# A change to a kernel

A Trainium2 kernel in Tile. Each change is traced through the code before it is run; then its result is given, and at the end why.

## The inputs

From the reference program:

~~~python
D_MODEL = 1024
BATCH = 1
SEQ = 256
DEPTH = 2
PLE_DIM = 256
D_FF = 2752
M_HEADS = 4
M_HEAD_DIM = 256
M_WIDTH = M_HEADS * M_HEAD_DIM
M_CHUNK = 64
CONV_K = 4
A_Q_HEADS = 16
A_KV_HEADS = 4
A_HEAD_DIM = 64
A_GROUP = A_Q_HEADS // A_KV_HEADS
A_WIDTH = A_Q_HEADS * A_HEAD_DIM
A_KV_WIDTH = A_KV_HEADS * A_HEAD_DIM
WINDOW = 128
A_BLOCK = 128
EPS = 1e-6
N_IN = 4 * M_WIDTH + 2 * M_HEADS + A_WIDTH + 2 * A_KV_WIDTH + 2 * D_MODEL
kernel_name = "hybrid_mlstm_swa_macaron_ple"
_drawn_inputs = setup_inputs
def setup_inputs(seed: int = 0) -> dict:
    key = jax.random.key(seed)
    ks = jax.random.split(key, 32)
    def w(k, fan_in, fan_out, scale=1.0):
        return jax.random.normal(k, (DEPTH, fan_in, fan_out), jnp.float32) * (scale * fan_in ** -0.5)
    def gain(k, n):
        return 1.0 + 0.05 * jax.random.normal(k, (DEPTH, n), jnp.float32)
    f_bias = jnp.linspace(3.0, 6.0, M_HEADS, dtype=jnp.float32)[None, :] + 0.1 * jax.random.normal(ks[10], (DEPTH, M_HEADS), jnp.float32)
    return {
        "x": jax.random.normal(ks[0], (BATCH, SEQ, D_MODEL), jnp.float32),
        "p": jax.random.normal(ks[1], (DEPTH, BATCH, SEQ, PLE_DIM), jnp.float32),
        "ffn1_norm": gain(ks[2], D_MODEL),
        "ffn1_w_gate": w(ks[3], D_MODEL, D_FF),
        "ffn1_w_up": w(ks[4], D_MODEL, D_FF),
        "ffn1_w_down": w(ks[5], D_FF, D_MODEL, 0.5),
        "mix_norm": gain(ks[6], D_MODEL),
        "w_in": w(ks[7], D_MODEL, N_IN),
        "m_conv_w": jax.random.normal(ks[8], (DEPTH, CONV_K, 2 * M_WIDTH), jnp.float32) * (CONV_K ** -0.5),
        "m_conv_b": 0.02 * jax.random.normal(ks[9], (DEPTH, 2 * M_WIDTH), jnp.float32),
        "m_igate_b": 0.1 * jax.random.normal(ks[11], (DEPTH, M_HEADS), jnp.float32),
        "m_fgate_b": f_bias,
        "m_out_norm": gain(ks[12], M_WIDTH),
        "a_q_norm": gain(ks[13], A_HEAD_DIM),
        "a_k_norm": gain(ks[14], A_HEAD_DIM),
        "a_sinks": 0.5 * jax.random.normal(ks[15], (DEPTH, A_Q_HEADS), jnp.float32),
        "w_branch_m": w(ks[16], M_WIDTH, D_MODEL),
        "w_branch_a": w(ks[17], A_WIDTH, D_MODEL),
        "w_out": w(ks[18], D_MODEL, D_MODEL, 0.5),
        "ffn2_norm": gain(ks[19], D_MODEL),
        "ffn2_w_gate": w(ks[20], D_MODEL, D_FF),
        "ffn2_w_up": w(ks[21], D_MODEL, D_FF),
        "ffn2_w_down": w(ks[22], D_FF, D_MODEL, 0.5),
        "ple_norm": gain(ks[23], D_MODEL),
        "ple_gate_w": w(ks[24], D_MODEL, D_MODEL),
        "ple_proj_w": w(ks[25], PLE_DIM, D_MODEL, 0.5),
    }
def setup_inputs(seed=0):
    import zlib
    import numpy as np
    out = dict(_drawn_inputs(seed))
    spreads = {}
    factors = {'ffn1_norm': 3.786,
     'mix_norm': 3.174,
     'm_conv_b': 46.192,
     'm_igate_b': 200.0,
     'm_out_norm': 5.676,
     'a_q_norm': 8.0,
     'a_k_norm': 8.0,
     'a_sinks': 56.852,
     'ffn2_norm': 4.157,
     'ple_norm': 37.663}
    for name, (base, spread) in spreads.items():
        noise = np.random.default_rng([zlib.crc32(name.encode()), seed]).standard_normal(out[name].shape)
        drawn = base * np.exp(spread * noise) if base else spread * noise
        out[name] = __import__('jax').numpy.asarray(drawn.astype(out[name].dtype))
    for name, factor in factors.items():
        out[name] = (out[name] * factor).astype(out[name].dtype)
    return out
~~~

## The kernel

This version passes the check below.

~~~python
from contextlib import ExitStack
import concourse.bass as bass
import concourse.tile as tile
from concourse import mybir
from concourse.masks import make_identity
from concourse._compat import with_exitstack
F32 = mybir.dt.float32
F32R = mybir.dt.float32r
BF16 = mybir.dt.bfloat16
AF = mybir.ActivationFunctionType
ALU = mybir.AluOpType
AX = mybir.AxisListType
PSUM = bass.MemoryType.PSUM
P = 128
D = 1024
T = 256
NT = T // P
KT = D // P
DEPTH = 2
F = 2752
NB = 512
HU, QU = 2048, 1024
MH = 4
MD = 256
AQ, AKV, AG, AD = 16, 4, 4, 64
EPS = 1e-6
NEG = -1e30
LATE = 6
VW = MD + 2
SLOT = MH * VW
C_V, C_O, C_IF, C_AQ, C_AKV, C_GM, C_GA = 2048, 3072, 4096, 4104, 5128, 5640, 6664
class Trunk:
    def __init__(self, ctx, tc, a, out):
        self.tc, self.nc, self.a, self.out = tc, tc.nc, a, out
        pool = lambda name, bufs, **k: ctx.enter_context(tc.tile_pool(name=name, bufs=bufs, **k))
        self.const = pool("const", 1)
        self.rawp = pool("raw", 2)
        self.wp = pool("w", 9)
        self.slots = pool("slots", 17)
        self.tmp = pool("tmp", 4)
        self.gp = pool("g", 1)
        self.sc = pool("sc", 5)
        self.small = pool("small", 6)
        self.mmp = pool("mm", 5, space=PSUM)
        self.aux = pool("aux", 3, space=PSUM)
        self.n = 0
        self.jobs, self.bg = [], []
        self.consts()
    def name(self, base):
        self.n += 1
        return f"{base}{self.n}"
    def job(self, load, run, needs=()):
        self.jobs.append((load, run, needs))
    def drive(self):
        ready = self.jobs[0][0]()
        for i, (_, run, needs) in enumerate(self.jobs):
            loaded, ready = ready, None
            for chain in needs:
                self.finish(chain)
            for step, _ in enumerate(run(loaded)):
                if step == 1 and i + 1 < len(self.jobs):
                    ready = self.jobs[i + 1][0]()
                for chain in list(self.bg):
                    self.advance(chain)
            if ready is None and i + 1 < len(self.jobs):
                ready = self.jobs[i + 1][0]()
        for chain in list(self.bg):
            self.finish(chain)
    def advance(self, chain):
        if next(chain[0], self) is self and chain in self.bg:
            self.bg.remove(chain)
    def finish(self, chain):
        while chain in self.bg:
            self.advance(chain)
    def later(self, chain):
        self.bg.append([chain])
        return self.bg[-1]
    def defer(self, fn, *args, steps=1):
        def chain():
            for _ in range(steps):
                yield
            fn(*args)
        return self.later(chain())
    def slot(self, base, dtype=F32):
        return self.slots.tile([P, SLOT], dtype, tag="S", name=self.name(base))
    def temp(self, base, dtype=F32):
        return self.tmp.tile([P, D], dtype, tag="T", name=self.name(base))
    def scr(self, base, dtype=F32):
        return self.sc.tile([P, NB], dtype, tag="sc", name=self.name(base))
    def col(self, base, n=1):
        return self.small.tile([P, n], F32, tag=f"c{n}", name=self.name(base))
    def bank(self, base, dtype=F32):
        return self.mmp.tile([P, NB], dtype, tag="mm", name=self.name(base))
    def abank(self, base, dtype=F32):
        return self.aux.tile([P, NB], dtype, tag="aux", name=self.name(base))
    def consts(self):
        nc, c = self.nc, self.const
        self.ident = c.tile([P, P], F32, name="ident")
        make_identity(nc, self.ident)
        self.identb = c.tile([P, P], BF16, name="identb")
        nc.vector.tensor_copy(self.identb, self.ident)
        self.mhalf = c.tile([P, 32], F32, name="mhalf")
        nc.vector.memset(self.mhalf, -0.5)
        self.h = [c.tile([P, D], F32, name=f"h{t}") for t in range(NT)]
        self.ones = c.tile([MH, P], F32, name="ones")
        nc.vector.memset(self.ones, 1.0)
        def mask(out, base, step, channel):
            nc.gpsimd.memset(out, 0.0)
            nc.gpsimd.affine_select(out=out, in_=out, compare_op=ALU.is_ge, fill=NEG, base=base,
                                    pattern=[[step, P]], channel_multiplier=channel)
        self.mask_st = c.tile([P, P], BF16, name="mask_st")
        mask(self.mask_st, 0, 1, -1)
        self.band = c.tile([P, 2 * P], BF16, name="band")
        mask(self.band[:, :P], -1, 1, -1)
        mask(self.band[:, P:], 0, -1, 1)
    def stream(self, *srcs):
        nc = self.nc
        _, k, n = srcs[0].shape
        raw = self.rawp.tile([P, HU], F32, tag="raw", name=self.name("raw"))
        p0 = 0
        for src in srcs:
            p = src.shape[0]
            nc.sync.dma_start(raw[p0 : p0 + p, : k * n].rearrange("p (k n) -> p k n", k=k), src)
            p0 += p
        run = QU // n
        return [self.parts(raw, i * n, min(run, k - i), n) for i in range(0, k, run)]
    def parts(self, raw, c0, k, n, p=slice(0, P)):
        nc = self.nc
        wh = self.wp.tile([P, QU], F32R, tag="wh", name=self.name("wh"))[:, : k * n]
        wl = self.wp.tile([P, QU], F32R, tag="wl", name=self.name("wl"))[:, : k * n]
        src = raw[p, c0 : c0 + k * n]
        nc.scalar.copy(wh[p], src)
        nc.vector.tensor_tensor(wl[p], src, wh[p].bitcast(F32), op=ALU.subtract)
        return tuple(x.rearrange("p (k n) -> p k n", k=k) for x in (wh, wl))
    def unit(self, w, c0, n=NB):
        src = w[:, c0 : c0 + n].rearrange("(k p) n -> p k n", p=P)
        k = min(KT, HU // n)
        return self.numbered(sum((self.stream(src[:, i : i + k, :]) for i in range(0, KT, k)), []))
    def pair(self, w, c0):
        return [self.unit(w, c0), self.unit(w, c0 + NB)]
    @staticmethod
    def numbered(parts):
        k0, out = 0, []
        for wh, wl in parts:
            out.append((k0, wh, wl))
            k0 += wh.shape[1]
        return out
    def mm3(self, ps, xh, xl, wh, wl, start, stop):
        mm = self.nc.tensor.matmul
        mm(ps, xh, wh, start=start, stop=False)
        mm(ps, xh, wl, start=False, stop=False)
        mm(ps, xl, wh, start=False, stop=stop)
    def project(self, unit, xT, t, base):
        xh, xl = xT
        n = unit[0][1].shape[2]
        ps = self.bank(base)[:, :n]
        tok = slice(t * P, (t + 1) * P)
        for k0, wh, wl in unit:
            for k in range(wh.shape[1]):
                self.mm3(ps, xh(k0 + k, tok), xl(k0 + k, tok), wh[:, k, :], wl[:, k, :],
                         k0 + k == 0, k0 + k == KT - 1)
        return ps
    def projections(self, xT, base, use):
        def run(units):
            for t in range(NT):
                for n, unit in enumerate(units):
                    use(n, t, self.project(unit, xT, t, base))
                    yield
        return run
    def split(self, hi, lo, src):
        self.nc.scalar.copy(hi, src)
        self.nc.vector.tensor_tensor(lo, src, hi.bitcast(F32), op=ALU.subtract)
    def transposes(self, src, n):
        ps = self.abank("tp")
        for j in range(n):
            self.nc.tensor.transpose(ps[:, j * P : (j + 1) * P], src[:, j * P : (j + 1) * P], self.ident)
        return ps[:, : n * P].rearrange("p (j t) -> p j t", j=n)
    def to_T(self, src, xT, k0, t, n=4):
        ps = self.transposes(src, n)
        tok = slice(t * P, (t + 1) * P)
        self.split(xT[0](k0, tok, n), xT[1](k0, tok, n), ps)
    def new_T(self, base, nk=KT):
        def part():
            tiles = [self.slot(base, F32R)[:, : 4 * T].rearrange("p (k t) -> p k t", k=4) for _ in range(0, nk, 4)]
            return lambda k, tok=slice(0, T), n=None, p=slice(0, P): (
                tiles[k // 4][p, k % 4, tok] if n is None else tiles[k // 4][p, k % 4 : k % 4 + n, tok])
        return part(), part()
    def gain(self, vec):
        g = self.gp.tile([P, D], F32, tag="g", name=self.name("g"))
        self.nc.sync.dma_start(g, vec[None, :].to_broadcast([P, D]))
        return g
    def sumsq(self, t, n, ss):
        junk = self.scr("sq")
        self.nc.scalar.activation(junk, self.h[t][:, n * NB : (n + 1) * NB], AF.Square, scale=1.0 / 32.0,
                                  accum_out=ss[:, n : n + 1])
    def power(self, out, x):
        self.nc.gpsimd.tensor_tensor(out, x, self.mhalf[:, : x.shape[-1]], op=ALU.pow)
    def norm(self, t, ss, g, xT):
        nc = self.nc
        ms, r = self.col("ms"), self.col("r")
        nc.vector.scalar_tensor_tensor(ms, ss[:, 0:1], EPS, ss[:, 1:2], op0=ALU.add, op1=ALU.add)
        self.power(r, ms)
        for n in range(2):
            xn = self.scr("xn")
            s = slice(n * NB, (n + 1) * NB)
            nc.vector.scalar_tensor_tensor(xn, self.h[t][:, s], r, g[:, s], op0=ALU.mult, op1=ALU.mult)
            yield_to = self.defer(self.to_T, xn, xT, n * 4, t)
        return yield_to
    def sink(self, scale, following):
        nc, ssq, g = self.nc, {}, []
        def prepare():
            if following is not None:
                g.append(self.gain(following[0]))
        def then(n, t, y):
            hv = self.h[t][:, n * NB : (n + 1) * NB]
            nc.vector.scalar_tensor_tensor(hv, y, scale, hv, op0=ALU.mult, op1=ALU.add)
            if following is None:
                nc.sync.dma_start(self.out[0, t * P : (t + 1) * P, n * NB : (n + 1) * NB], hv)
                return
            if n == 0:
                ssq[t] = self.col("ss", 2)
            self.sumsq(t, n, ssq[t])
            if n == 1:
                self.norm(t, ssq[t], g[0], following[1])
        return prepare, then
    def ffn(self, xT, wg, wu, wd, sink):
        nc = self.nc
        prepare, then = sink
        nk = (F + P - 1) // P
        rest = F - (nk - 1) * P
        low = slice(P - rest, P)
        hT = self.new_T("hid", nk)
        def to_last(hid, k0, t):
            ps = self.abank("tp")
            nc.tensor.transpose(ps[:, :P], hid[:, :P], self.ident)
            nc.tensor.transpose(ps[:, P : 2 * P], hid[:, rest:], self.ident)
            tok = slice(t * P, (t + 1) * P)
            self.split(hT[0](k0, tok), hT[1](k0, tok), ps[:, :P])
            self.split(hT[0](k0 + 1, tok, p=low), hT[1](k0 + 1, tok, p=low), ps[low, P : 2 * P])
        def chunk(c0):
            n = min(NB, F - c0)
            def run(units):
                for t in range(NT):
                    pg = self.project(units[0], xT, t, "pg")
                    sg, hid = self.scr("sg")[:, :n], self.scr("hd")[:, :n]
                    nc.scalar.activation(sg, pg, AF.Silu)
                    yield
                    pu = self.project(units[1], xT, t, "pu")
                    nc.vector.tensor_tensor(hid, sg, pu, op=ALU.mult)
                    if n == NB:
                        self.defer(self.to_T, hid, hT, c0 // P, t)
                    else:
                        self.defer(to_last, hid, c0 // P, t)
                    yield
            self.job(lambda: [self.unit(wg, c0, n), self.unit(wu, c0, n)], run)
        for c0 in range(0, F, NB):
            chunk(c0)
        acc = {}
        def tile_mm(t, n, k, part):
            wh, wl = part
            if k == 0:
                acc[t, n] = self.bank("dn")
            q = slice(0, P) if k < nk - 1 else low
            tok, s = slice(t * P, (t + 1) * P), slice(n * NB, (n + 1) * NB)
            self.mm3(acc[t, n], hT[0](k, tok, p=q), hT[1](k, tok, p=q), wh[q, 0, s], wl[q, 0, s], k == 0, k == nk - 1)
        def rows(k0):
            if k0 + 2 < nk:
                return self.stream(wd[k0 * P : (k0 + 2) * P, :].rearrange("(k p) n -> p k n", p=P))
            raw = self.rawp.tile([P, HU], F32, tag="raw", name=self.name("raw"))
            nc.sync.dma_start(raw[:, :D], wd[k0 * P : (k0 + 1) * P, :])
            nc.sync.dma_start(raw[low, D:], wd[(k0 + 1) * P :, :])
            return [self.parts(raw, 0, 1, D), self.parts(raw, D, 1, D, low)]
        def early(k0):
            def run(parts):
                for i, part in enumerate(parts):
                    for t in range(NT):
                        for n in range(2):
                            tile_mm(t, n, k0 + i, part)
                    yield
            self.job(lambda: rows(k0), run)
        late = nk - LATE
        for k0 in range(0, late, 2):
            early(k0)
        def load():
            prepare()
            return sum((rows(k0) for k0 in range(late, nk, 2)), [])
        def run(parts):
            for t in range(NT):
                for n in range(2):
                    for i, part in enumerate(parts):
                        tile_mm(t, n, late + i, part)
                    then(n, t, acc[t, n])
                    yield
        self.job(load, run)
    def ple(self, l, xT, sink):
        nc, a = self.nc, self.a
        prepare, then = sink
        pT = self.new_T("pT", 2)
        def load():
            prepare()
            for t in range(NT):
                pt = self.scr("p")[:, :256]
                nc.sync.dma_start(pt, a["p"][l, 0, t * P : (t + 1) * P, :])
                self.to_T(pt, pT, 0, t, 2)
            wp = self.stream(a["ple_proj_w"][l].rearrange("(k p) n -> p k n", p=P))
            return wp, self.pair(a["ple_gate_w"][l], 0)
        def run(loaded):
            wp, units = loaded
            for t in range(NT):
                tok = slice(t * P, (t + 1) * P)
                pp = []
                for n in range(2):
                    s = slice(n * NB, (n + 1) * NB)
                    pp.append(self.bank("pp"))
                    for k in range(2):
                        self.mm3(pp[n], pT[0](k, tok), pT[1](k, tok), wp[k][0][:, 0, s], wp[k][1][:, 0, s],
                                 k == 0, k == 1)
                for n in range(2):
                    pg = self.project(units[n], xT, t, "pg")
                    sg = self.scr("sg")
                    nc.scalar.activation(sg, pg, AF.Sigmoid)
                    nc.vector.tensor_tensor(sg, sg, pp[n], op=ALU.mult)
                    then(n, t, sg)
                    yield
        self.job(load, run)
    def mix(self, l, xT, sink):
        nc, a = self.nc, self.a
        w_in = a["w_in"][l]
        prepare, then = sink
        half = lambda n: slice(n * NB, (n + 1) * NB)
        att, rec = Swa(self, l), Mlstm(self, l, xT)
        def first():
            self.per_feature(l)
            return self.pair(w_in, C_AQ)
        self.job(first, self.projections(xT, "q", att.queries))
        def keys(loaded):
            for t in range(NT):
                att.keys(t, self.project(loaded[0], xT, t, "kv"))
                yield
            chain.append(self.later(att.run()))
            rec.log_gates(loaded[1])
            yield
        chain = []
        self.job(lambda: (self.unit(w_in, C_AKV), rec.gate_weights(w_in)), keys)
        self.job(lambda: self.pair(w_in, C_V), self.projections(xT, "v", rec.values))
        ga, og, gm = [], rec.og, []
        def gate(c0, out, gain=None):
            g = []
            def load():
                out.extend(self.slot("gate") for _ in range(NT))
                if gain is not None:
                    g.append(self.gain(gain))
                return self.pair(w_in, c0)
            def use(n, t, ps):
                o = out[t][:, half(n)]
                nc.scalar.activation(o, ps, AF.Sigmoid)
                if g:
                    nc.vector.tensor_tensor(o, o, g[0][:, half(n)], op=ALU.mult)
            self.job(load, self.projections(xT, "gt", use))
        gate(C_GA, ga)
        gate(C_O, og, a["m_out_norm"][l])
        wa = a["w_branch_a"][l].rearrange("(b g j d) n -> g d b j n", b=2, g=2, j=4)
        def load_a():
            return [self.numbered(sum((self.stream(*[wa[g, :, b, :, half(n)] for g in range(2)]) for b in range(2)), []))
                    for n in range(2)]
        def use_a(n, t, ps):
            o = ga[t][:, half(n)]
            nc.vector.tensor_tensor(o, o, ps, op=ALU.mult)
        self.job(load_a, self.projections(att.haT, "ya", use_a), chain)
        for hp in range(MH // 2):
            for part in range(2):
                rec.qk_job(w_in, part, hp)
        gate(C_GM, gm)
        mT = self.new_T("mT")
        def use_m(n, t, ps):
            mg = self.scr("mg")
            nc.vector.tensor_tensor(mg, gm[t][:, half(n)], ps, op=ALU.mult)
            nc.vector.tensor_tensor(mg, mg, ga[t][:, half(n)], op=ALU.add)
            self.defer(self.to_T, mg, mT, n * 4, t)
        self.job(lambda: self.pair(a["w_branch_m"][l], 0), self.projections(rec.hmT, "ym", use_m), rec.chains)
        def load_o():
            prepare()
            return self.pair(a["w_out"][l], 0)
        self.job(load_o, self.projections(mT, "yo", then))
    def per_feature(self, l):
        nc, a = self.nc, self.a
        nc_t = 2 * D // P
        rows = self.scr("rows")[:, :P]
        n = 5 * nc_t
        nc.sync.dma_start(rows[: 4 * nc_t], a["m_conv_w"][l].rearrange("k (c p) -> (k c) p", p=P))
        nc.sync.dma_start(rows[4 * nc_t : n], a["m_conv_b"][l].rearrange("(c p) -> c p", p=P))
        for i, key in enumerate(("a_q_norm", "a_k_norm")):
            for g in range(2):
                nc.sync.dma_start(rows[n + i : n + i + 1, g * AD : (g + 1) * AD], a[key][l][None, :])
        ps = self.abank("tp")
        nc.tensor.transpose(ps[:, : n + 2], rows[: n + 2], self.ident[: n + 2, : n + 2])
        cols = self.small.tile([P, n + 2], F32, tag="feat", bufs=2, name=self.name("feat"))
        nc.vector.tensor_copy(cols, ps[:, : n + 2])
        self.conv_w = lambda k, c: cols[:, k * nc_t + c : k * nc_t + c + 1]
        self.gq, self.gk = cols[:, n : n + 1], cols[:, n + 1 : n + 2]
    def run(self, stages=None):
        nc, a = self.nc, self.a
        plan = []
        for l in range(DEPTH):
            f = lambda i, l=l: (lambda xT, sink: self.ffn(xT, a[f"ffn{i}_w_gate"][l], a[f"ffn{i}_w_up"][l],
                                                     a[f"ffn{i}_w_down"][l], sink))
            plan += [(a["ffn1_norm"][l], f(1), 0.5),
                     (a["mix_norm"][l], lambda xT, sink, l=l: self.mix(l, xT, sink), 1.0),
                     (a["ffn2_norm"][l], f(2), 0.5),
                     (a["ple_norm"][l], lambda xT, sink, l=l: self.ple(l, xT, sink), 1.0)]
        if stages is not None:
            plan = [plan[i] for i in stages]
        xT = self.new_T("uT")
        for t in range(NT):
            nc.sync.dma_start(self.h[t], a["x"][0, t * P : (t + 1) * P, :])
        g = self.gain(plan[0][0])
        for t in range(NT):
            ss = self.col("ss", 2)
            for n in range(2):
                self.sumsq(t, n, ss)
            self.finish(self.norm(t, ss, g, xT))
        for chain in list(self.bg):
            self.finish(chain)
        for i, (_, block, scale) in enumerate(plan):
            following = None
            if i + 1 < len(plan):
                following = (plan[i + 1][0], self.new_T("uT"))
            block(xT, self.sink(scale, following))
            xT = following and following[1]
        self.drive()
class Mlstm:
    def __init__(self, tr, l, xT):
        self.tr, self.nc, self.l, self.xT = tr, tr.nc, l, xT
        self.og, self.v, self.chains = [], {}, []
        self.hmT = tr.new_T("hmT")
        self.q = {}
    def gate_weights(self, w_in):
        tr, nc = self.tr, self.nc
        raw = tr.small.tile([P, KT, 2 * MH], F32, tag="wif", bufs=1, name=tr.name("wif"))
        nc.sync.dma_start(raw, w_in[:, C_IF : C_IF + 2 * MH].rearrange("(k p) n -> p k n", p=P))
        w = [tr.slot("wif", F32R)[:, : KT * P].rearrange("p (k n) -> p k n", k=KT) for _ in range(2)]
        for x in w:
            nc.gpsimd.memset(x.bitcast(F32), 0.0)
        for i in range(2):
            o = (slice(None), slice(None), slice(32 * i, 32 * i + MH))
            tr.split(w[0][o], w[1][o], raw[:, :, i * MH : (i + 1) * MH])
        self.bias = []
        for key in ("m_igate_b", "m_fgate_b"):
            b = tr.small.tile([MH, 1], F32, tag=key, bufs=2, name=tr.name(key))
            nc.sync.dma_start(b, tr.a[key][self.l][:, None])
            self.bias.append(b)
        return w
    def log_gates(self, w):
        tr, nc = self.tr, self.nc
        ps = tr.abank("if")[:, :T]
        for k in range(KT):
            tr.mm3(ps, w[0][:, k, :], w[1][:, k, :], self.xT[0](k), self.xT[1](k), k == 0, k == KT - 1)
        G = [tr.scr("gates")[:MH].rearrange("h (r t) -> h r t", r=2) for _ in range(3)]
        I, LF, Fs, A, M, m = (G[r // 2][:, r % 2, :] for r in range(6))
        e, a0x = A, I[:, :P]
        nM = tr.small.tile([MH, T + P], F32, tag="nM", bufs=1, name=tr.name("nM"))
        nc.vector.tensor_scalar(I, ps[:MH], self.bias[0], None, op0=ALU.add)
        nc.scalar.copy(LF, ps[32 : 32 + MH])
        nc.vector.tensor_scalar(LF, LF, self.bias[1], None, op0=ALU.add)
        nc.vector.scalar_tensor_tensor(e, LF, -1.0, LF, op0=ALU.mult, op1=ALU.max)
        nc.scalar.activation(e, e, AF.Exp, scale=-1.0)
        nc.scalar.activation(e, e, AF.Ln, bias=1.0)
        nc.vector.scalar_tensor_tensor(LF, LF, 0.0, e, op0=ALU.min, op1=ALU.subtract)
        blk = [slice(b * P, (b + 1) * P) for b in range(NT)]
        for b in blk:
            nc.vector.tensor_tensor_scan(Fs[:, b], tr.ones, LF[:, b], 0.0, op0=ALU.mult, op1=ALU.add)
        nc.vector.tensor_tensor(A, I, Fs, op=ALU.subtract)
        nc.vector.tensor_tensor_scan(M[:, blk[0]], tr.ones, A[:, blk[0]], 0.0, op0=ALU.mult, op1=ALU.max)
        nc.vector.tensor_tensor(m[:, blk[0]], Fs[:, blk[0]], M[:, blk[0]], op=ALU.add)
        nc.vector.tensor_tensor_scan(M[:, blk[1]], tr.ones, A[:, blk[1]], m[:, P - 1 : P], op0=ALU.mult, op1=ALU.max)
        nc.vector.tensor_tensor(m[:, blk[1]], Fs[:, blk[1]], M[:, blk[1]], op=ALU.add)
        nc.vector.tensor_scalar(a0x, A[:, blk[0]], Fs[:, P - 1 : P], None, op0=ALU.add)
        nc.vector.tensor_scalar(nM[:, :T], M, -1.0, None, op0=ALU.mult)
        nc.vector.tensor_scalar(nM[:, T:], M[:, blk[1]], -1.0, None, op0=ALU.mult)
        self.nM = nM
        tr.defer(self.gate_columns, (A[:, blk[0]], a0x, A[:, blk[1]], m[:, blk[0]], m[:, blk[1]]), steps=2)
    def gate_columns(self, rows):
        tr, nc = self.tr, self.nc
        pc = tr.abank("tp")[:, : 5 * MH]
        for i, r in enumerate(rows):
            nc.tensor.transpose(pc[:, i * MH : (i + 1) * MH], r, tr.ident[:MH, :MH])
        self.cols = tr.small.tile([P, 5, MH], F32, tag="gcols", bufs=1, name=tr.name("gcols"))
        nc.vector.tensor_copy(self.cols, pc.rearrange("p (i h) -> p i h", i=5))
        self.em = tr.small.tile([P, NT, MH], F32, tag="em", bufs=1, name=tr.name("em"))
        nc.scalar.activation(self.em, self.cols[:, 3:5, :], AF.Exp, scale=-1.0)
    def values(self, n, t, ps):
        tr = self.tr
        if n == 0:
            for part in range(2):
                v = tr.slot("v", F32R).rearrange("p (h n) -> p h n", h=MH)
                self.nc.gpsimd.memset(v[:, :, MD : MD + 1].bitcast(F32), 1.0 - part)
                self.nc.gpsimd.memset(v[:, :, MD + 1 :].bitcast(F32), 0.0)
                self.v[t, part] = v
        s = (slice(None), slice(2 * n, 2 * n + 2), slice(0, MD))
        tr.split(self.v[t, 0][s], self.v[t, 1][s], ps.rearrange("p (h n) -> p h n", h=2))
    def qk_job(self, w_in, part, hp):
        tr, nc, xT = self.tr, self.nc, self.xT
        c0 = part * D + hp * NB
        def run(unit):
            for i in range(2):
                ps = tr.bank("z").rearrange("p (c t) -> p c t", c=2)
                acc = tr.scr("cv").rearrange("p (c t) -> p c t", c=2)
                for c in range(2):
                    cc = slice((2 * i + c) * P, (2 * i + c + 1) * P)
                    for k0, wh, wl in unit:
                        for k in range(wh.shape[1]):
                            kk = k0 + k
                            for w, x in ((wh, 0), (wh, 1), (wl, 0)):
                                nc.tensor.matmul(ps[:, c, :], w[:, k, cc], xT[x](kk), start=kk + c + x == 0 and w is wh,
                                                 stop=kk == KT - 1 and w is wl, skip_group_check=True)
                    f = c0 // P + 2 * i + c
                    w = [tr.conv_w(k, f) for k in range(5)]
                    z, o = ps[:, c, :], acc[:, c, :]
                    nc.scalar.activation(o, z, AF.Identity, bias=w[4], scale=w[3])
                    for s in (1, 2, 3):
                        nc.vector.scalar_tensor_tensor(o[:, s:], z[:, : T - s], w[3 - s], o[:, s:], op0=ALU.mult,
                                                       op1=ALU.add)
                y = tr.scr("cy")
                nc.scalar.activation(y, acc.rearrange("p c t -> p (c t)"), AF.Silu)
                hl = tr.slot("qk", F32R)[:, : 2 * NB].rearrange("p (x n) -> p x n", x=2)
                tr.split(hl[:, 0], hl[:, 1], y)
                hl = [hl[:, x].rearrange("p (c t) -> p c t", c=2) for x in range(2)]
                hd = 2 * hp + i
                if part == 0:
                    self.q[hd] = hl
                else:
                    self.chains.append(tr.later(self.head(hd, self.q[hd], hl)))
                yield
        tr.job(lambda: tr.unit(w_in, c0), run)
    def head(self, hd, q, k):
        tr, nc, cols, v = self.tr, self.nc, self.cols, self.v
        yield
        spans = ((0, slice(0, T), slice(0, T)), (1, slice(P, T), slice(T, T + P)))
        N = T + P
        sp = tr.abank("st")[:, :N]
        first = True
        for s, tt, o in spans:
            ss = slice(s * P, (s + 1) * P)
            for c in range(2):
                for x, y in ((0, 0), (0, 1), (1, 0)):
                    nc.tensor.matmul(sp[:, o], k[x][:, c, ss], q[y][:, c, tt], start=first, stop=c == 1 and x == 1,
                                     skip_group_check=True)
                    first = False
        wp = tr.abank("wt")[:, :N]
        nc.tensor.matmul(wp, tr.ident[:MH, hd : hd + 1].to_broadcast([MH, P]), self.nM, start=True, stop=False,
                         skip_group_check=True)
        for o in (slice(0, P), slice(T, T + P)):
            nc.tensor.matmul(wp[:, o], tr.identb, tr.mask_st, start=False, stop=True, skip_group_check=True)
        w = tr.scr("w")[:, :N]
        for i in range(3):
            o = slice(i * P, (i + 1) * P)
            nc.scalar.activation(w[:, o], wp[:, o], AF.Exp, bias=cols[:, i, hd : hd + 1])
        nc.vector.scalar_tensor_tensor(w, sp, 1.0 / 16.0, w, op0=ALU.mult, op1=ALU.mult)
        pt = tr.temp("mp", F32R)[:, : 2 * N].rearrange("p (x n) -> p x n", x=2)
        tr.split(pt[:, 0], pt[:, 1], w)
        yield
        for t in range(NT):
            ps = tr.abank("num")[:, :VW]
            pairs = [(0, slice(0, P))] if t == 0 else [(0, slice(P, T)), (1, slice(T, N))]
            for i, (s, o) in enumerate(pairs):
                tr.mm3(ps, pt[:, 0, o], pt[:, 1, o], v[s, 0][:, hd, :], v[s, 1][:, hd, :], i == 0, i == len(pairs) - 1)
            den, r, ss, c = tr.col("den"), tr.col("r"), tr.col("ss"), tr.col("c")
            pd = ps[:, MD : MD + 1]
            nc.vector.tensor_tensor(den, pd, self.em[:, t, hd : hd + 1], op=ALU.max)
            nc.vector.scalar_tensor_tensor(den, pd, -1.0, den, op0=ALU.mult, op1=ALU.max)
            nc.vector.reciprocal(r, den)
            nc.vector.tensor_scalar(den, r, 1.0 / 16.0, None, op0=ALU.mult)
            nc.scalar.activation(tr.scr("hm")[:, :MD], ps[:, :MD], AF.Square, scale=den, accum_out=ss)
            nc.vector.tensor_scalar(ss, ss, EPS, None, op0=ALU.add)
            tr.power(c, ss)
            nc.vector.tensor_tensor(c, c, r, op=ALU.mult)
            o = self.og[t][:, hd * MD : (hd + 1) * MD]
            nc.vector.scalar_tensor_tensor(o, ps[:, :MD], c, o, op0=ALU.mult, op1=ALU.mult)
        yield
        for t in range(NT):
            tr.to_T(self.og[t][:, hd * MD : (hd + 1) * MD], self.hmT, 2 * hd, t, 2)
class Swa:
    def __init__(self, tr, l):
        self.tr, self.nc = tr, tr.nc
        self.l = l
        self.haT = self.qT = tr.new_T("qT")
        self.vpad = {}
    def prepare(self):
        tr, nc, a, l = self.tr, self.nc, self.tr.a, self.l
        for s in range(NT):
            v = tr.slot("vpad", F32R)[:, : 2 * NB].rearrange("p (x h d) -> p x h d", x=2, h=AKV)
            nc.gpsimd.memset(v.bitcast(F32), 0.0)
            for part in range(2):
                self.vpad[s, part] = v[:, part]
        self.kT = tr.slot("kT", F32R)[:, : 4 * T].rearrange("p (x b t) -> p x b t", x=2, b=2)
        self.sink = tr.small.tile([P, AQ], F32, tag="sink", bufs=2, name=tr.name("sink"))
        nc.sync.dma_start(self.sink, a["a_sinks"][l][None, :].to_broadcast([P, AQ]))
        self.nsink = tr.small.tile([P, AQ], F32, tag="nsink", bufs=2, name=tr.name("nsink"))
        nc.vector.tensor_scalar(self.nsink, self.sink, -1.0, None, op0=ALU.mult)
    def rms(self, ps, n):
        tr, nc = self.tr, self.nc
        sq, ss, r = tr.scr("sq")[:, : n * AD], tr.col("s8", 8)[:, :n], tr.col("r8", 8)[:, :n]
        nc.scalar.activation(sq, ps, AF.Square, scale=1.0 / 8.0)
        nc.vector.tensor_reduce(ss, sq.rearrange("p (h d) -> p h d", d=AD), axis=AX.X, op=ALU.add)
        nc.vector.tensor_scalar(ss, ss, EPS, None, op0=ALU.add)
        tr.power(r, ss)
        return r
    def put(self, hi, lo, src, gain):
        self.nc.scalar.mul(hi, src, gain)
        self.nc.vector.scalar_tensor_tensor(lo, src, gain, hi.bitcast(F32), op0=ALU.mult, op1=ALU.subtract)
    def keys(self, t, ps):
        tr, nc = self.tr, self.nc
        n = AKV * AD
        r = self.rms(ps[:, :n], AKV)
        kn = tr.scr("kn")[:, :n]
        nc.vector.tensor_tensor(kn.rearrange("p (h d) -> p h d", d=AD), ps[:, :n].rearrange("p (h d) -> p h d", d=AD),
                                r[:, :, None].to_broadcast([P, AKV, AD]), op=ALU.mult)
        for g in range(2):
            v = ps[:, n:].rearrange("p (b g d) -> p b g d", g=2, d=AD)[:, :, g, :]
            o = [self.vpad[t, part].rearrange("p (b g) d -> p b g d", g=2)[:, :, g, g * AD : (g + 1) * AD]
                 for part in range(2)]
            tr.split(o[0], o[1], v)
        tok = slice(t * P, (t + 1) * P)
        tr.defer(lambda: self.put(self.kT[:, 0, :, tok], self.kT[:, 1, :, tok], tr.transposes(kn, 2), tr.gk))
    def queries(self, p, t, ps):
        tr, nc = self.tr, self.nc
        if p + t == 0:
            self.prepare()
        r = self.rms(ps, 8)
        qn = tr.scr("qn")
        for g in range(2):
            nc.vector.tensor_tensor(
                qn.rearrange("p (j g d) -> p g j d", g=2, d=AD)[:, g],
                ps.rearrange("p (g j d) -> p g j d", g=2, d=AD)[:, g],
                r[:, 4 * g : 4 * g + 4, None].to_broadcast([P, 4, AD]), op=ALU.mult)
        tok = slice(t * P, (t + 1) * P)
        tr.defer(lambda: self.put(self.qT[0](4 * p, tok, 4), self.qT[1](4 * p, tok, 4), tr.transposes(qn, 4), tr.gq))
    def run(self):
        groups = [(t, p, g) for t in range(NT) for p in range(2) for g in range(2)]
        n = len(groups)
        pr, ptd, out = {}, {}, {}
        yield
        for i in range(n + 2):
            if i >= 2:
                self.output(*groups[i - 2], ptd.pop(i - 2), out)
            if 1 <= i <= n:
                ptd[i - 1] = self.transposed(*groups[i - 1], pr.pop(i - 1))
            if i < n:
                pr[i] = self.weights(*groups[i])
            yield
    def weights(self, t, p, g):
        tr, nc = self.tr, self.nc
        S = (t + 1) * P
        per = NB // S
        kv = 2 * p + g
        rows = slice(g * AD, (g + 1) * AD)
        tok = slice(t * P, (t + 1) * P)
        hd = slice(4 * kv, 4 * kv + 4)
        pr = tr.temp("pr")[:, : 4 * S].rearrange("p (j s) -> p j s", j=4)
        mx, den, es = tr.col("mx", 4), tr.col("dn", 4), tr.col("es", 4)
        for j0 in range(0, 4, per):
            ps = tr.abank("sc").rearrange("p (j s) -> p j s", j=per)
            mask = tr.band[:, 2 * P - S :]
            nc.tensor.matmul(ps, tr.identb, mask[:, None, :].to_broadcast([P, per, S]), start=True, stop=False,
                             skip_group_check=True)
            for j in range(per):
                for x, y in ((0, 0), (0, 1), (1, 0)):
                    nc.tensor.matmul(ps[:, j, :], self.qT[x](4 * p + j0 + j, tok, p=rows), self.kT[rows, y, p, :S],
                                     start=False, stop=x == 1, skip_group_check=True)
            js = slice(j0, j0 + per)
            nc.vector.tensor_reduce(mx[:, js], ps, axis=AX.X, op=ALU.max)
            nc.vector.scalar_tensor_tensor(mx[:, js], mx[:, js], -0.125, self.nsink[:, hd][:, js], op0=ALU.mult,
                                           op1=ALU.min)
            for j in range(per):
                i = j0 + j
                nc.scalar.activation(pr[:, i, :], ps[:, j, :], AF.Exp, scale=0.125, bias=mx[:, i : i + 1],
                                     accum_out=den[:, i : i + 1])
        nc.vector.tensor_tensor(es, mx, self.sink[:, hd], op=ALU.add)
        nc.scalar.activation(es, es, AF.Exp)
        nc.vector.tensor_tensor(den, den, es, op=ALU.add)
        nc.vector.reciprocal(den, den)
        for j in range(4):
            nc.vector.tensor_scalar(pr[:, j, :], pr[:, j, :], den[:, j : j + 1], None, op0=ALU.mult)
        return pr
    def transposed(self, t, p, g, pr):
        tr, nc = self.tr, self.nc
        ptd = []
        for s in range(t + 1):
            ps = tr.abank("tp")
            for j in range(4):
                nc.tensor.transpose(ps[:, j * P : (j + 1) * P], pr[:, j, s * P : (s + 1) * P], tr.ident)
            ptd.append(tr.temp("ptd", F32R).rearrange("p (x n) -> p x n", x=2))
            tr.split(ptd[s][:, 0], ptd[s][:, 1], ps)
        return ptd
    def output(self, t, p, g, ptd, out):
        tr = self.tr
        if g == 0:
            out[p] = tr.abank("ha")
        for s in range(t + 1):
            tr.mm3(out[p], self.vpad[s, 0][:, 2 * p + g, :], self.vpad[s, 1][:, 2 * p + g, :], ptd[s][:, 0],
                   ptd[s][:, 1], g + s == 0, g == 1 and s == t)
        if g == 1:
            tok = slice(t * P, (t + 1) * P)
            tr.split(self.haT[0](4 * p, tok, 4), self.haT[1](4 * p, tok, 4),
                     out[p].rearrange("p (j t) -> p j t", j=4))
@with_exitstack
def tile_trunk(ctx: ExitStack, tc: tile.TileContext, a, out, stages=None):
    Trunk(ctx, tc, a, out).run(stages)
_INS = ["x", "p", "ffn1_norm", "ffn1_w_gate", "ffn1_w_up", "ffn1_w_down", "mix_norm", "w_in", "m_conv_w", "m_conv_b",
        "m_igate_b", "m_fgate_b", "m_out_norm", "a_q_norm", "a_k_norm", "a_sinks", "w_branch_m", "w_branch_a",
        "w_out", "ffn2_norm", "ffn2_w_gate", "ffn2_w_up", "ffn2_w_down", "ple_norm", "ple_gate_w", "ple_proj_w"]
def kernel(**inputs):
    import numpy as np
    import concourse.bacc as bacc
    from concourse.bass_utils import run_bass_kernel_spmd
    nc = bacc.Bacc("TRN2", target_bir_lowering=False, num_devices=1)
    arrays, args = {}, {}
    for name in _INS:
        arr = np.ascontiguousarray(inputs[name])
        arrays[f"in_{name}_dram"] = arr
        args[name] = nc.dram_tensor(f"in_{name}_dram", arr.shape, mybir.dt.from_np(arr.dtype), kind="ExternalInput").ap()
    out = nc.dram_tensor("out_0_dram", (1, T, D), F32, kind="ExternalOutput").ap()
    with tile.TileContext(nc) as tc:
        tile_trunk(tc, args, out)
    r = run_bass_kernel_spmd(nc, [arrays], core_ids=[0])
    return r.results[0]["out_0_dram"]
~~~

## The check

Each version is built for the chip and then run in the instruction-level simulator with its race detector on. The run must end, and the outputs must be finite and agree with the reference within bounds. A version can fail by a data race, a semaphore race, a deadlock, NaN or inf, wrong values, a read of memory that it has not written, or a refusal by the build. The simulator fills memory that was never written with NaN and refuses most reads of bytes that still belong to an earlier tile. Tile gives a tile its slot at its first write; tiles of one tag take their slots in the order in which the code first writes them, while other ready work may be reordered; a deadlock over slots is found when the kernel is built.

## Change 1, to the kernel above

~~~diff
--- before.py
+++ after.py
@@ -353,9 +353,9 @@
                 return self.pair(w_in, c0)
             def use(n, t, ps):
                 o = out[t][:, half(n)]
-                nc.scalar.activation(o, ps, AF.Sigmoid)
+                nc.scalar.activation(o, ps, AF.Tanh, scale=0.5)
                 if g:
-                    nc.vector.tensor_tensor(o, o, g[0][:, half(n)], op=ALU.mult)
+                    nc.vector.scalar_tensor_tensor(o, o, 1.0, g[0][:, half(n)], op0=ALU.add, op1=ALU.mult)
             self.job(load, self.projections(xT, "gt", use))
         gate(C_GA, ga)
         gate(C_O, og, a["m_out_norm"][l])
@@ -365,7 +365,7 @@
                     for n in range(2)]
         def use_a(n, t, ps):
             o = ga[t][:, half(n)]
-            nc.vector.tensor_tensor(o, o, ps, op=ALU.mult)
+            nc.vector.scalar_tensor_tensor(o, o, 1.0, ps, op0=ALU.add, op1=ALU.mult)
         self.job(load_a, self.projections(att.haT, "ya", use_a), chain)
         for hp in range(MH // 2):
             for part in range(2):
@@ -374,7 +374,7 @@
         mT = self.new_T("mT")
         def use_m(n, t, ps):
             mg = self.scr("mg")
-            nc.vector.tensor_tensor(mg, gm[t][:, half(n)], ps, op=ALU.mult)
+            nc.vector.scalar_tensor_tensor(mg, gm[t][:, half(n)], 1.0, ps, op0=ALU.add, op1=ALU.mult)
             nc.vector.tensor_tensor(mg, mg, ga[t][:, half(n)], op=ALU.add)
             self.defer(self.to_T, mg, mT, n * 4, t)
         self.job(lambda: self.pair(a["w_branch_m"][l], 0), self.projections(rec.hmT, "ym", use_m), rec.chains)
@@ -405,7 +405,7 @@
             f = lambda i, l=l: (lambda xT, sink: self.ffn(xT, a[f"ffn{i}_w_gate"][l], a[f"ffn{i}_w_up"][l],
                                                      a[f"ffn{i}_w_down"][l], sink))
             plan += [(a["ffn1_norm"][l], f(1), 0.5),
-                     (a["mix_norm"][l], lambda xT, sink, l=l: self.mix(l, xT, sink), 1.0),
+                     (a["mix_norm"][l], lambda xT, sink, l=l: self.mix(l, xT, sink), 0.5),
                      (a["ffn2_norm"][l], f(2), 0.5),
                      (a["ple_norm"][l], lambda xT, sink, l=l: self.ple(l, xT, sink), 1.0)]
         if stages is not None:
@@ -513,15 +513,16 @@
                             for w, x in ((wh, 0), (wh, 1), (wl, 0)):
                                 nc.tensor.matmul(ps[:, c, :], w[:, k, cc], xT[x](kk), start=kk + c + x == 0 and w is wh,
                                                  stop=kk == KT - 1 and w is wl, skip_group_check=True)
-                    f = c0 // P + 2 * i + c
-                    w = [tr.conv_w(k, f) for k in range(5)]
-                    z, o = ps[:, c, :], acc[:, c, :]
-                    nc.scalar.activation(o, z, AF.Identity, bias=w[4], scale=w[3])
-                    for s in (1, 2, 3):
-                        nc.vector.scalar_tensor_tensor(o[:, s:], z[:, : T - s], w[3 - s], o[:, s:], op0=ALU.mult,
-                                                       op1=ALU.add)
-                y = tr.scr("cy")
-                nc.scalar.activation(y, acc.rearrange("p c t -> p (c t)"), AF.Silu)
+                taps = [[tr.conv_w(k, c0 // P + 2 * i + c) for k in range(5)] for c in range(2)]
+                for c, w in enumerate(taps):
+                    nc.scalar.activation(acc[:, c, :], ps[:, c, :], AF.Identity, bias=w[4], scale=w[3])
+                for s in (1, 2, 3):
+                    for c, w in enumerate(taps):
+                        o = acc[:, c, s:]
+                        nc.vector.scalar_tensor_tensor(o, ps[:, c, : T - s], w[3 - s], o, op0=ALU.mult, op1=ALU.add)
+                y, acc = tr.scr("cy"), acc.rearrange("p c t -> p (c t)")
+                nc.scalar.activation(y, acc, AF.Tanh, scale=0.5)
+                nc.vector.scalar_tensor_tensor(y, y, 1.0, acc, op0=ALU.add, op1=ALU.mult)
                 hl = tr.slot("qk", F32R)[:, : 2 * NB].rearrange("p (x n) -> p x n", x=2)
                 tr.split(hl[:, 0], hl[:, 1], y)
                 hl = [hl[:, x].rearrange("p (c t) -> p c t", c=2) for x in range(2)]
@@ -555,7 +556,7 @@
         for i in range(3):
             o = slice(i * P, (i + 1) * P)
             nc.scalar.activation(w[:, o], wp[:, o], AF.Exp, bias=cols[:, i, hd : hd + 1])
-        nc.vector.scalar_tensor_tensor(w, sp, 1.0 / 16.0, w, op0=ALU.mult, op1=ALU.mult)
+        nc.vector.scalar_tensor_tensor(w, sp, 1.0 / 64.0, w, op0=ALU.mult, op1=ALU.mult)
         pt = tr.temp("mp", F32R)[:, : 2 * N].rearrange("p (x n) -> p x n", x=2)
         tr.split(pt[:, 0], pt[:, 1], w)
         yield
@@ -573,7 +574,7 @@
             nc.scalar.activation(tr.scr("hm")[:, :MD], ps[:, :MD], AF.Square, scale=den, accum_out=ss)
             nc.vector.tensor_scalar(ss, ss, EPS, None, op0=ALU.add)
             tr.power(c, ss)
-            nc.vector.tensor_tensor(c, c, r, op=ALU.mult)
+            nc.vector.scalar_tensor_tensor(c, c, 0.5, r, op0=ALU.mult, op1=ALU.mult)
             o = self.og[t][:, hd * MD : (hd + 1) * MD]
             nc.vector.scalar_tensor_tensor(o, ps[:, :MD], c, o, op0=ALU.mult, op1=ALU.mult)
         yield
@@ -705,7 +706,10 @@
                      out[p].rearrange("p (j t) -> p j t", j=4))
 @with_exitstack
 def tile_trunk(ctx: ExitStack, tc: tile.TileContext, a, out, stages=None):
-    Trunk(ctx, tc, a, out).run(stages)
+    from concourse.engine_type import EngineType
+    k = Trunk(ctx, tc, a, out)
+    with tc.manual_schedule(engines={EngineType.PE}):
+        k.run(stages)
 _INS = ["x", "p", "ffn1_norm", "ffn1_w_gate", "ffn1_w_up", "ffn1_w_down", "mix_norm", "w_in", "m_conv_w", "m_conv_b",
         "m_igate_b", "m_fgate_b", "m_out_norm", "a_q_norm", "a_k_norm", "a_sinks", "w_branch_m", "w_branch_a",
         "w_out", "ffn2_norm", "ffn2_w_gate", "ffn2_w_up", "ffn2_w_down", "ple_norm", "ple_gate_w", "ple_proj_w"]
@@ -720,7 +724,7 @@
         arrays[f"in_{name}_dram"] = arr
         args[name] = nc.dram_tensor(f"in_{name}_dram", arr.shape, mybir.dt.from_np(arr.dtype), kind="ExternalInput").ap()
     out = nc.dram_tensor("out_0_dram", (1, T, D), F32, kind="ExternalOutput").ap()
-    with tile.TileContext(nc) as tc:
+    with tile.TileContext(nc, schedule_with_timeline_sim=True) as tc:
         tile_trunk(tc, args, out)
     r = run_bass_kernel_spmd(nc, [arrays], core_ids=[0])
     return r.results[0]["out_0_dram"]
~~~

### Trace

**Step 1. Inventory, in diff order.**
- `gate.use`: Sigmoid becomes `AF.Tanh, scale=0.5`. The gain multiply becomes `(o + 1.0) * g`. Same S slots, mm bank and g tile.
- `use_a`: `(o + 1) * ps`, PSUM as in1.
- `use_m`: `(gm + 1) * ps`, then adds `ga`.
- `plan`: the mix scale goes from 1.0 to 0.5.
- `qk_job`: taps interleaved over c; Silu becomes Tanh plus a vector op; tags mm, sc and S.
- `head`: 1/16 becomes 1/64 on the scores; `c` gets a factor 0.5.
- `tile_trunk`: `run` is wrapped in `tc.manual_schedule(engines={EngineType.PE})`.
- `kernel`: `schedule_with_timeline_sim=True`.

**Step 2. Are the branch gates still right?** sigmoid(x) = 0.5(1 + tanh(x/2)). `ga` ends as 2·sig·ya and `mg` starts as 2·sig·ym. Their sum is doubled, `mT` is doubled and `yo` is linear in it. `hv = 0.5*y + hv` in `then` restores it. No norm lies between `mT` and `w_out`. The doubling cancels.

**Step 3. Output gate.** `og` carries 2·sig·gain. In `head`, `c = 0.5*c*r` and `o = ps*c*o`, so the 2 cancels. `c` is computed from `ss`, which reads only `ps` and `den`, never `og`. Only `gate(C_O, ...)` fills `g`; `ga` and `gm` stay raw tanh, and each gets its +1 exactly once.

**Step 4. Silu.** `y = (tanh(acc/2) + 1) * acc` is 2·silu. Both q and k are doubled, so `sp` is 4 times larger, and 1/64 against 1/16 cancels this before `w` feeds numerator and denominator alike. `v` does not pass through `qk_job`. The constants agree.

**Step 5. Conv taps and operands.** For s = 1 and c = 0, `o = acc[:, 0, 1:]` and in0 is `ps[:, 0, :255]`; for s = 3, `acc[:, c, 3:]` has 253 elements against `: 253`. The Identity activation writes all 256 elements first. Each c gets its adds in the same order as before. Rebinding `acc` occurs after the last 3-D use, in an expression whose right side is evaluated first. Each vector op has at most one PSUM tensor, the limit the Trainium skill's PSUM page gives. The in-place `y` update has matching positions. `acc` and `y` are two of 5 sc slots, allocated in the old order.

**Step 6. Accuracy.** 1 + tanh loses relative precision at large negative inputs, but the absolute error is near 1e-7, times |acc| for the silu. That is small beside outputs of order one.

**Step 7. What does a fixed PE order require?** On its name and argument, `manual_schedule(engines={PE})` keeps TensorE instructions in traced order while ACT, DVE and DMA remain free. The body of that call is not printed. The requirement is that no matmul needs a tile whose slot is released only by a later matmul. The tightest tags are wh and wl, with `self.wp = pool("w", 9)`, hence 9 slots for each tag.

**Step 8. Ordinary pair job.** `unit` with n = 512 has k = min(8, 2048//512) = 4, hence two streams; `run = QU // n` = 2 gives 2 parts per stream. This makes 4 parts per unit and 8 per pair. The next job's load is traced at step 1 of the current job, while the current 8 are still needed for t = 1. The next parts wait for the current job's matmuls, which all precede the next job's matmuls in PE order. The ScalarE and VectorE copies may be passed by the evacuations that are ready. 8 ≤ 9, so no cycle.

**Step 9. Other loads.** FFN chunks: 4 + 4 = 8 parts at n = 512. The last has n = 192, k = min(8, 10) = 8, run = 5, hence parts of 5 and 3, 4 in all. Early rows: 2 parts. Late rows: three times 2 = 6. `load_a`: sources [64, 4, 512] in g pairs, 2 parts per b, 8 in all. Keys: 4, with the gate weights in S slots. `qk_job`: 4. All fit.

**Step 10. The ple load.** `wp = self.stream(...)` has shape [128, 2, 1024]; `run = 1024 // 1024` = 1, so 2 parts. `self.pair(ple_gate_w)` adds 8. The total is 10 wh tiles and 10 wl tiles against 9 slots each. First writes come in code order: wp0, wp1, unit0 parts 0..3, unit1 parts 0..3. The tenth is unit1 part 3, holding k = 6 and 7.

Can one of the first nine be released before the tenth is needed? The PE order of `run` is:
- t = 0: `pp[0]`, `pp[1]` with wp0 and wp1;
- t = 0, n = 0: `project(units[0])`, k 0..7;
- t = 0, n = 1: `project(units[1])`, k 0..5 on parts 0..2, then k = 6 on part 3;
- t = 1: `pp` again with wp0 and wp1, then both units again.

At t = 0, n = 1, k = 6, wp0 and wp1 still have readers in t = 1; unit0's four parts have readers in t = 1; unit1's parts 0..2 do too. All nine slots are held. The copy that writes unit1 part 3 waits for a release; the first possible one is wp0 after its last t = 1 matmul. In a fixed PE order that matmul stands behind k = 6, which waits for the copy. This is a cycle.

**Step 11. Why could the version before run with the same ten?** With a free PE order, the t = 1 `pp` matmuls may pass the stalled k = 6. Banks: tag mm has 5; pp0, pp1, pg0 and pg1 are first written (pg1 from part 0), the fifth serves the next pp0, and pg0's bank, released after its Sigmoid, can serve the next pp1. Then wp0 and wp1 are released and part 3 arrives. So the earlier code had a legal way out that used PE reordering, and the wrapper removes exactly that. `drive` adds no help: `bg` chains release no wh tile.

**Step 12. PSUM and S slots under the new order.** At the ple load the early hT tiles, k 0..15, are already finished; the late job needs only 4 S tiles, and 2 for pT and 4 for the new uT fit in 17. No second cycle is seen there. The Trainium skill does not say what timeline scheduling does; it should affect order, not data.

**Step 13. Weighing.** The arithmetic hunks cancel exactly and their operands are legal. The fixed PE order against ten live weight parts in nine slots closes a cycle in the ple block of layer 0, on every schedule of the other engines. The build would be expected to find it when slots are allocated. The remaining doubt is whether `manual_schedule` really pins the order, since its body is unseen. The forecast is a deadlock.

Verdict before the run: it deadlocks (chance of passing: 18 in 100).

### Result

The version deadlocked.

~~~text
DeadlockException: Deadlock detected!
Tile g1407_7394 (needed by I-7395, InstDMACopy from kernel.py::190) is waiting for a slot of tag 'g' of pool 'g' (bufs=1); all of that tag's slots are held by g1122_5823.
Tile wh1150_5885 (needed by I-5887, InstTensorCopy from kernel.py::132) is waiting for a slot of tag 'wh' of pool 'w' (bufs=9); all of that tag's slots are held by wh1128_5841, wh1130_5845, wh1133_5851, wh1135_5855, wh1138_5861, wh1140_5865, wh1143_5871, wh1145_5875, wh1148_5881.
Tile raw1181_6063 (needed by I-6064, InstDMACopy from kernel.py::123) is waiting for a slot of tag 'raw' of pool 'raw' (bufs=2); all of that tag's slots are held by raw1147_5879, raw1176_6053.
If the tiles on a line above must be live at the same time, raise bufs= for their tag or give some of them another tag.
  line 727, in kernel: with tile.TileContext(nc, schedule_with_timeline_sim=True) as tc:
~~~

## Trying a fix

Step 10 found it: `wh1150`, needed by I-5887, is the tenth part; `wh1128` and `wh1130` are the two `wp` parts, and `wh1133` to `wh1148` fill the other seven of `bufs=9`. At least one of these nine parts, for instance one of the two `wp` parts, needs its last matmuls before `units[1]` reaches `wh1150`.

~~~diff
--- before.py
+++ after.py
@@ -307,18 +307,19 @@
         def run(loaded):
             wp, units = loaded
+            pp = {}
             for t in range(NT):
                 tok = slice(t * P, (t + 1) * P)
-                pp = []
                 for n in range(2):
                     s = slice(n * NB, (n + 1) * NB)
-                    pp.append(self.bank("pp"))
+                    pp[t, n] = self.bank("pp")
                     for k in range(2):
-                        self.mm3(pp[n], pT[0](k, tok), pT[1](k, tok), wp[k][0][:, 0, s], wp[k][1][:, 0, s],
+                        self.mm3(pp[t, n], pT[0](k, tok), pT[1](k, tok), wp[k][0][:, 0, s], wp[k][1][:, 0, s],
                                  k == 0, k == 1)
+            for t in range(NT):
                 for n in range(2):
                     pg = self.project(units[n], xT, t, "pg")
                     sg = self.scr("sg")
                     nc.scalar.activation(sg, pg, AF.Sigmoid)
-                    nc.vector.tensor_tensor(sg, sg, pp[n], op=ALU.mult)
+                    nc.vector.tensor_tensor(sg, sg, pp[t, n], op=ALU.mult)
                     then(n, t, sg)
                     yield
~~~

All `wp` matmuls now stand before the first `project`, so two slots of each weight tag come free before `units[1]` needs its last part. Four `pp` banks plus one `pg` fill the five mm banks exactly; each `pg` is released by its Sigmoid, which needs no later matmul. No SBUF is added. The `g` and `raw` waits look like consequences. The remaining risk is a hidden cycle in layer 1, whose blocks repeat layer 0's loads. Chance of passing: 87 in 100.

The patched version passed the check.

The run confirms that the build finds no deadlock with `manual_schedule` kept and that the values agree; the patched version was not run on a chip. The patch cures the fault. It frees the slots of both `wp` parts, but the job is short by only one slot of each weight tag, so the release of one `wp` part would have been enough for the tenth part. It gives up mm room: at first four `pp` banks leave one for `pg`, so the second gate projection waits for a release. Giving the `wp` parts a job of their own might also mend it.

## Why change 1 failed

The deciding rule comes from the message's `bufs=9` and from the code. In a fixed TensorE order, a part that must wait for a slot needs one whose last reader stands earlier in that order. In the original kernel the t = 1 `pp` matmuls were free to run ahead of the stalled projection, which likely protected the same ten parts.

On a chip. The build stops while the instructions are being ordered, so no program exists and nothing reaches a chip.

The trace in hindsight. Step 10 decided it, and step 9's counts (8, 4, 2, 6, 8, 4, 4) recount correctly. Steps 7 and 13 guessed from its name what `manual_schedule` does; the deadlock fits that guess, and so does the pass after a change to the traced order alone. Step 11's way out through free PE order is supported by the original kernel's pass, though no printed schedule shows it.

Step 12 saw no second cycle, and the build of the patched version found none. Its doubt about timeline scheduling is answered for this version: `schedule_with_timeline_sim=True` is still in place and the outputs agree. The failing run computed no value. The pass supports steps 2 to 6 together, within the bounds of the check, but tests no arithmetic hunk alone.

To carry over. When a change fixes the issue order of TensorE, look at the first matmul that reads each tile: that tile, together with the tiles of its tag written before it that still have a reader there or later in that order, must not exceed the tag's `bufs`. A job may load more tiles than `bufs` where enough of them have had their last read by then, as in the patched version. A job with one tile more than `bufs`, all read again in a second pass, may have passed before only because matmuls could be reordered.
